# PSUM allocated as one eight-bank tensor, and the second PEER layer's expert-row dot products reading a PSUM copy of the normalised activations

A Trainium2 kernel in raw Bass, reviewed for correctness before it was run.

## The reference

~~~python
import math
import jax, jax.numpy as jnp
from jax import lax
import numpy as np
D_MODEL = 1024
BATCH = 1
SEQ = 512
DEPTH = 2
DEC_BATCH = 8
DEC_SEQ = 8
PAST_LEN = 4096
PAGE_SIZE = 128
ROPE_THETA = 500000.0
NORM_EPS = 1e-6
NEG_INF = -1e30
N_MLA_LAYERS = (DEPTH + 1) // 2
N_SWA_LAYERS = DEPTH // 2
MLA_HEADS = 16
MLA_Q_LORA = 384
MLA_KV_LORA = 256
MLA_NOPE = 64
MLA_ROPE = 32
MLA_V = 64
MLA_QBLK = 128
MLA_SCALE = (MLA_NOPE + MLA_ROPE) ** -0.5
SWA_HEADS = 16
SWA_KV_HEADS = 4
SWA_GROUP = SWA_HEADS // SWA_KV_HEADS
SWA_HEAD_DIM = D_MODEL // SWA_HEADS
SWA_ROT = SWA_HEAD_DIM // 4
SWA_SCALE = SWA_HEAD_DIM ** -0.5
WINDOW = 128
PEER_HEADS = 8
PEER_N_KEYS = 128
PEER_N_EXPERTS = PEER_N_KEYS * PEER_N_KEYS
PEER_TOPK = 16
PEER_KEY_DIM = 256
PEER_HALF = PEER_KEY_DIM // 2
PEER_BLOCK = 64
kernel_name = 'hybrid_mla_swa_peer_adaln_step'
def rmsnorm(x, g):
    xf = x.astype(jnp.float32)
    y = xf * lax.rsqrt(jnp.mean(xf * xf, axis=-1, keepdims=True) + NORM_EPS)
    return (y * g.astype(jnp.float32)).astype(x.dtype)
def rope(x, pos, rot_dim):
    half = rot_dim // 2
    inv_freq = ROPE_THETA ** (-jnp.arange(half, dtype=jnp.float32) * 2.0 / rot_dim)
    ang = pos.astype(jnp.float32)[:, None] * inv_freq[None, :]
    shape = (pos.shape[0],) + (1,) * (x.ndim - 3) + (half,)
    cos = jnp.cos(ang).reshape(shape)
    sin = jnp.sin(ang).reshape(shape)
    xf = x[..., :rot_dim].astype(jnp.float32)
    x1, x2 = xf[..., :half], xf[..., half:]
    rot = jnp.concatenate([x1 * cos - x2 * sin, x2 * cos + x1 * sin], axis=-1).astype(x.dtype)
    return jnp.concatenate([rot, x[..., rot_dim:]], axis=-1)
def modulation(c, w, b):
    m = jax.nn.silu(c) @ w + b
    return jnp.split(m[:, None, :], 6, axis=-1)
def modulate(x, g, shift, scale):
    return rmsnorm(x, g) * (1.0 + scale) + shift
def mla_project(h, pos, w_in, q_norm, kv_norm, w_uq):
    B, T, _ = h.shape
    z = h @ w_in
    cq = rmsnorm(z[..., :MLA_Q_LORA], q_norm)
    ckv = rmsnorm(z[..., MLA_Q_LORA:MLA_Q_LORA + MLA_KV_LORA], kv_norm)
    kpe = rope(z[..., MLA_Q_LORA + MLA_KV_LORA:], pos, MLA_ROPE)
    q = (cq @ w_uq).reshape(B, T, MLA_HEADS, MLA_NOPE + MLA_ROPE)
    q_nope = q[..., :MLA_NOPE]
    q_pe = rope(q[..., MLA_NOPE:], pos, MLA_ROPE)
    return q_nope, q_pe, ckv, kpe
def mla_prompt(h, pos, w_in, q_norm, kv_norm, w_uq, w_uk, w_uv, w_o):
    B, S, _ = h.shape
    q_nope, q_pe, ckv, kpe = mla_project(h, pos, w_in, q_norm, kv_norm, w_uq)
    k_nope = jnp.einsum('bsl,lhn->bshn', ckv, w_uk)
    v = jnp.einsum('bsl,lhd->bshd', ckv, w_uv)
    nb = S // MLA_QBLK
    to_blocks = lambda t: jnp.moveaxis(t.reshape((B, nb, MLA_QBLK) + t.shape[2:]), 1, 0)
    k_pos = jnp.arange(S)
    def block(args):
        qn, qp, n = args
        q_pos = n * MLA_QBLK + jnp.arange(MLA_QBLK)
        s = (jnp.einsum('bqhn,bkhn->bhqk', qn, k_nope)
             + jnp.einsum('bqhr,bkr->bhqk', qp, kpe)).astype(jnp.float32) * MLA_SCALE
        s = jnp.where(k_pos[None, :] <= q_pos[:, None], s, NEG_INF)
        p = jax.nn.softmax(s, axis=-1).astype(v.dtype)
        return jnp.einsum('bhqk,bkhd->bqhd', p, v)
    o = lax.map(block, (to_blocks(q_nope), to_blocks(q_pe), jnp.arange(nb)))
    o = jnp.moveaxis(o, 0, 1).reshape(B, S, MLA_HEADS * MLA_V)
    return o @ w_o, ckv, kpe
def mla_sample(h, pos, cache_ckv, cache_kpe, page_table, w_in, q_norm, kv_norm, w_uq, w_uk, w_uv, w_o):
    DB, T, _ = h.shape
    q_nope, q_pe, ckv, kpe = mla_project(h, pos, w_in, q_norm, kv_norm, w_uq)
    past_ckv = cache_ckv[page_table].reshape(DB, -1, MLA_KV_LORA)
    past_kpe = cache_kpe[page_table].reshape(DB, -1, MLA_ROPE)
    keys_ckv = jnp.concatenate([past_ckv, ckv], axis=1)
    keys_kpe = jnp.concatenate([past_kpe, kpe], axis=1)
    k_pos = jnp.arange(keys_ckv.shape[1])
    q_lat = jnp.einsum('bqhn,lhn->bqhl', q_nope, w_uk)
    s = (jnp.einsum('bqhl,bkl->bhqk', q_lat, keys_ckv)
         + jnp.einsum('bqhr,bkr->bhqk', q_pe, keys_kpe)).astype(jnp.float32) * MLA_SCALE
    s = jnp.where(k_pos[None, :] <= pos[:, None], s, NEG_INF)
    p = jax.nn.softmax(s, axis=-1).astype(keys_ckv.dtype)
    o_lat = jnp.einsum('bhqk,bkl->bqhl', p, keys_ckv)
    o = jnp.einsum('bqhl,lhd->bqhd', o_lat, w_uv).reshape(DB, T, MLA_HEADS * MLA_V)
    return o @ w_o, ckv, kpe
def sink_attention(q, k, v, mask, sinks):
    s = jnp.einsum('nqkgd,nskd->nkgqs', q, k).astype(jnp.float32) * SWA_SCALE
    s = jnp.where(mask[:, None, None], s, NEG_INF)
    sink = jnp.broadcast_to(sinks.astype(jnp.float32).reshape(1, SWA_KV_HEADS, SWA_GROUP, 1, 1),
                            s.shape[:-1] + (1,))
    p = jax.nn.softmax(jnp.concatenate([s, sink], axis=-1), axis=-1)[..., :-1]
    return jnp.einsum('nkgqs,nskd->nqkgd', p.astype(v.dtype), v)
def swa_project(h, pos, w_qkv, b_qkv):
    B, T, _ = h.shape
    z = h @ w_qkv + b_qkv
    nq = SWA_HEADS * SWA_HEAD_DIM
    nk = SWA_KV_HEADS * SWA_HEAD_DIM
    q = z[..., :nq].reshape(B, T, SWA_KV_HEADS, SWA_GROUP, SWA_HEAD_DIM)
    k = z[..., nq:nq + nk].reshape(B, T, SWA_KV_HEADS, SWA_HEAD_DIM)
    v = z[..., nq + nk:].reshape(B, T, SWA_KV_HEADS, SWA_HEAD_DIM)
    return rope(q, pos, SWA_ROT), rope(k, pos, SWA_ROT), v
def swa_prompt(h, pos, w_qkv, b_qkv, sinks, w_o):
    B, S, _ = h.shape
    q, k, v = swa_project(h, pos, w_qkv, b_qkv)
    nb = S // WINDOW
    qb = q.reshape(B * nb, WINDOW, SWA_KV_HEADS, SWA_GROUP, SWA_HEAD_DIM)
    def band(t):
        tb = t.reshape(B, nb, WINDOW, SWA_KV_HEADS, SWA_HEAD_DIM)
        prev = jnp.concatenate([jnp.zeros_like(tb[:, :1]), tb[:, :-1]], axis=1)
        return jnp.concatenate([prev, tb], axis=2).reshape(B * nb, 2 * WINDOW, SWA_KV_HEADS, SWA_HEAD_DIM)
    blk = jnp.arange(nb)[:, None, None]
    q_pos = blk * WINDOW + jnp.arange(WINDOW)[None, :, None]
    k_pos = (blk - 1) * WINDOW + jnp.arange(2 * WINDOW)[None, None, :]
    mask = (k_pos >= 0) & (k_pos <= q_pos) & (q_pos - k_pos < WINDOW)
    mask = jnp.broadcast_to(mask[None], (B,) + mask.shape).reshape(B * nb, WINDOW, 2 * WINDOW)
    o = sink_attention(qb, band(k), band(v), mask, sinks).reshape(B, S, SWA_HEADS * SWA_HEAD_DIM)
    n_buf = min(WINDOW, S)
    return o @ w_o, k[:, S - n_buf:], v[:, S - n_buf:]
def swa_sample(h, pos, buf_k, buf_v, w_qkv, b_qkv, sinks, w_o):
    DB, T, _ = h.shape
    q, k, v = swa_project(h, pos, w_qkv, b_qkv)
    n_buf = buf_k.shape[1]
    k_all = jnp.concatenate([buf_k, k], axis=1)
    v_all = jnp.concatenate([buf_v, v], axis=1)
    k_pos = PAST_LEN - n_buf + jnp.arange(n_buf + T)
    mask = (k_pos[None, :] <= pos[:, None]) & (pos[:, None] - k_pos[None, :] < WINDOW)
    o = sink_attention(q, k_all, v_all, mask[None], sinks).reshape(DB, T, SWA_HEADS * SWA_HEAD_DIM)
    return o @ w_o, k_all[:, -n_buf:], v_all[:, -n_buf:]
def peer(h, w_q, sub_keys, u_tab, v_tab):
    B, T, D = h.shape
    n = B * T
    xt = h.reshape(n, D)
    q = (xt @ w_q).reshape(n, PEER_HEADS, 2, PEER_HALF)
    s = jnp.einsum('nhpd,hpkd->nhpk', q, sub_keys).astype(jnp.float32)
    s_top, i_top = lax.top_k(s, PEER_TOPK)
    cand_s = (s_top[:, :, 0, :, None] + s_top[:, :, 1, None, :]).reshape(n, PEER_HEADS, PEER_TOPK * PEER_TOPK)
    cand_i = (i_top[:, :, 0, :, None] * PEER_N_KEYS + i_top[:, :, 1, None, :]).reshape(n, PEER_HEADS, PEER_TOPK * PEER_TOPK)
    best_s, best_pos = lax.top_k(cand_s, PEER_TOPK)
    experts = jnp.take_along_axis(cand_i, best_pos, axis=-1)
    gates = jax.nn.softmax(best_s, axis=-1).astype(h.dtype)
    pad = (-n) % PEER_BLOCK
    nb = (n + pad) // PEER_BLOCK
    xb = jnp.pad(xt, ((0, pad), (0, 0))).reshape(nb, PEER_BLOCK, D)
    eb = jnp.pad(experts, ((0, pad), (0, 0), (0, 0))).reshape(nb, PEER_BLOCK, PEER_HEADS, PEER_TOPK)
    gb = jnp.pad(gates, ((0, pad), (0, 0), (0, 0))).reshape(nb, PEER_BLOCK, PEER_HEADS, PEER_TOPK)
    def block(args):
        x_b, e_b, g_b = args
        u = u_tab[e_b]
        act = jax.nn.gelu(jnp.einsum('td,thkd->thk', x_b, u), approximate=False)
        return jnp.einsum('thk,thkd->td', g_b * act, v_tab[e_b])
    out = lax.map(block, (xb, eb, gb))
    return out.reshape(nb * PEER_BLOCK, D)[:n].reshape(B, T, D)
def setup_inputs(seed: int = 0) -> dict:
    key = jax.random.key(seed)
    ks = jax.random.split(key, 30)
    def nrm(k, shape, scale):
        return jax.random.normal(k, shape, jnp.float32) * scale
    d = D_MODEL
    n_pages = PAST_LEN // PAGE_SIZE
    used = DEC_BATCH * n_pages
    n_pool = used + max(1, used // 4)
    page_table = jax.random.permutation(ks[0], n_pool)[:used].reshape(DEC_BATCH, n_pages).astype(jnp.int32)
    n_buf = min(WINDOW, PAST_LEN)
    mla_in = MLA_Q_LORA + MLA_KV_LORA + MLA_ROPE
    swa_in = (SWA_HEADS + 2 * SWA_KV_HEADS) * SWA_HEAD_DIM
    return {
        'x_prompt': nrm(ks[1], (BATCH, SEQ, d), 1.0),
        'x_sample': nrm(ks[2], (DEC_BATCH, DEC_SEQ, d), 1.0),
        'cache_mla_ckv': nrm(ks[3], (N_MLA_LAYERS, n_pool, PAGE_SIZE, MLA_KV_LORA), 1.0),
        'cache_mla_kpe': nrm(ks[4], (N_MLA_LAYERS, n_pool, PAGE_SIZE, MLA_ROPE), 1.0),
        'cache_swa_k': nrm(ks[5], (N_SWA_LAYERS, DEC_BATCH, n_buf, SWA_KV_HEADS, SWA_HEAD_DIM), 1.0),
        'cache_swa_v': nrm(ks[6], (N_SWA_LAYERS, DEC_BATCH, n_buf, SWA_KV_HEADS, SWA_HEAD_DIM), 1.0),
        'page_table': page_table,
        'c_prompt': nrm(ks[7], (BATCH, d), 1.0),
        'c_sample': nrm(ks[8], (DEC_BATCH, d), 1.0),
        'ln1_g': 1.0 + nrm(ks[9], (DEPTH, d), 0.02),
        'ln2_g': 1.0 + nrm(ks[10], (DEPTH, d), 0.02),
        'w_mod': nrm(ks[11], (DEPTH, d, 6 * d), 0.5 * d ** -0.5),
        'b_mod': nrm(ks[12], (DEPTH, 6 * d), 0.01),
        'mla_w_in': nrm(ks[13], (N_MLA_LAYERS, d, mla_in), d ** -0.5),
        'mla_q_norm': 1.0 + nrm(ks[14], (N_MLA_LAYERS, MLA_Q_LORA), 0.02),
        'mla_kv_norm': 1.0 + nrm(ks[15], (N_MLA_LAYERS, MLA_KV_LORA), 0.02),
        'mla_w_uq': nrm(ks[16], (N_MLA_LAYERS, MLA_Q_LORA, MLA_HEADS * (MLA_NOPE + MLA_ROPE)), MLA_Q_LORA ** -0.5),
        'mla_w_uk': nrm(ks[17], (N_MLA_LAYERS, MLA_KV_LORA, MLA_HEADS, MLA_NOPE), MLA_KV_LORA ** -0.5),
        'mla_w_uv': nrm(ks[18], (N_MLA_LAYERS, MLA_KV_LORA, MLA_HEADS, MLA_V), MLA_KV_LORA ** -0.5),
        'mla_w_o': nrm(ks[19], (N_MLA_LAYERS, MLA_HEADS * MLA_V, d), (MLA_HEADS * MLA_V) ** -0.5),
        'swa_w_qkv': nrm(ks[20], (N_SWA_LAYERS, d, swa_in), d ** -0.5),
        'swa_b_qkv': nrm(ks[21], (N_SWA_LAYERS, swa_in), 0.01),
        'swa_sinks': nrm(ks[22], (N_SWA_LAYERS, SWA_HEADS), 1.0),
        'swa_w_o': nrm(ks[23], (N_SWA_LAYERS, SWA_HEADS * SWA_HEAD_DIM, d), (SWA_HEADS * SWA_HEAD_DIM) ** -0.5),
        'peer_w_q': nrm(ks[24], (DEPTH, d, PEER_HEADS * PEER_KEY_DIM), d ** -0.5),
        'peer_sub_keys': nrm(ks[25], (DEPTH, PEER_HEADS, 2, PEER_N_KEYS, PEER_HALF), PEER_HALF ** -0.5),
        'peer_u': nrm(ks[26], (DEPTH, PEER_N_EXPERTS, d), d ** -0.5),
        'peer_v': nrm(ks[27], (DEPTH, PEER_N_EXPERTS, d), PEER_HEADS ** -0.5),
        'final_g': 1.0 + nrm(ks[28], (d,), 0.02),
    }
def reference(x_prompt, x_sample, cache_mla_ckv, cache_mla_kpe, cache_swa_k, cache_swa_v, page_table,
              c_prompt, c_sample, ln1_g, ln2_g, w_mod, b_mod,
              mla_w_in, mla_q_norm, mla_kv_norm, mla_w_uq, mla_w_uk, mla_w_uv, mla_w_o,
              swa_w_qkv, swa_b_qkv, swa_sinks, swa_w_o,
              peer_w_q, peer_sub_keys, peer_u, peer_v, final_g):
    pos_p = jnp.arange(x_prompt.shape[1])
    pos_s = PAST_LEN + jnp.arange(x_sample.shape[1])
    x_p, x_s = x_prompt, x_sample
    ckv_p, kpe_p, ckv_s, kpe_s = [], [], [], []
    swk_p, swv_p, swk_s, swv_s = [], [], [], []
    for i in range(DEPTH):
        j = i // 2
        sh1p, sc1p, g1p, sh2p, sc2p, g2p = modulation(c_prompt, w_mod[i], b_mod[i])
        sh1s, sc1s, g1s, sh2s, sc2s, g2s = modulation(c_sample, w_mod[i], b_mod[i])
        hp = modulate(x_p, ln1_g[i], sh1p, sc1p)
        hs = modulate(x_s, ln1_g[i], sh1s, sc1s)
        if i % 2 == 0:
            op, a, b = mla_prompt(hp, pos_p, mla_w_in[j], mla_q_norm[j], mla_kv_norm[j], mla_w_uq[j],
                                  mla_w_uk[j], mla_w_uv[j], mla_w_o[j])
            os_, c, d = mla_sample(hs, pos_s, cache_mla_ckv[j], cache_mla_kpe[j], page_table,
                                   mla_w_in[j], mla_q_norm[j], mla_kv_norm[j], mla_w_uq[j],
                                   mla_w_uk[j], mla_w_uv[j], mla_w_o[j])
            ckv_p.append(a); kpe_p.append(b); ckv_s.append(c); kpe_s.append(d)
        else:
            op, a, b = swa_prompt(hp, pos_p, swa_w_qkv[j], swa_b_qkv[j], swa_sinks[j], swa_w_o[j])
            os_, c, d = swa_sample(hs, pos_s, cache_swa_k[j], cache_swa_v[j],
                                   swa_w_qkv[j], swa_b_qkv[j], swa_sinks[j], swa_w_o[j])
            swk_p.append(a); swv_p.append(b); swk_s.append(c); swv_s.append(d)
        x_p = x_p + g1p * op
        x_s = x_s + g1s * os_
        x_p = x_p + g2p * peer(modulate(x_p, ln2_g[i], sh2p, sc2p), peer_w_q[i], peer_sub_keys[i], peer_u[i], peer_v[i])
        x_s = x_s + g2s * peer(modulate(x_s, ln2_g[i], sh2s, sc2s), peer_w_q[i], peer_sub_keys[i], peer_u[i], peer_v[i])
    y_prompt = rmsnorm(x_p, final_g)
    y_sample = rmsnorm(x_s, final_g)
    return (y_prompt, y_sample,
            jnp.stack(ckv_p), jnp.stack(kpe_p), jnp.stack(ckv_s), jnp.stack(kpe_s),
            jnp.stack(swk_p), jnp.stack(swv_p), jnp.stack(swk_s), jnp.stack(swv_s))
_drawn_inputs = setup_inputs
def setup_inputs(seed=0):
    import zlib
    import numpy as np
    out = dict(_drawn_inputs(seed))
    spreads = {}
    factors = {'cache_mla_ckv': 5.002,
     'cache_mla_kpe': 7.565,
     'ln1_g': 2.765,
     'ln2_g': 4.71,
     'b_mod': 3.744,
     'mla_q_norm': 8.0,
     'mla_kv_norm': 3.013,
     'swa_b_qkv': 6.093,
     'swa_sinks': 8.0,
     'final_g': 2.739}
    for name, (base, spread) in spreads.items():
        noise = np.random.default_rng([zlib.crc32(name.encode()), seed]).standard_normal(out[name].shape)
        drawn = base * np.exp(spread * noise) if base else spread * noise
        out[name] = __import__('jax').numpy.asarray(drawn.astype(out[name].dtype))
    for name, factor in factors.items():
        out[name] = (out[name] * factor).astype(out[name].dtype)
    return out
~~~

## The kernel before

This version passed the check below.

Parts that the change does not touch are left out, as marked.

~~~python
from contextlib import ExitStack, contextmanager
import numpy as np
import concourse.bass as bass
from concourse import mybir
ALU = mybir.AluOpType
ACT = mybir.ActivationFunctionType
F32 = mybir.dt.float32
I32 = mybir.dt.int32
U32 = mybir.dt.uint32
AX_X = mybir.AxisListType.X
P = 128
D = 1024
DC = D // P
SEQ = 512
NTP = SEQ // P
NT = NTP + 1
DB = 8
DS = 8
NS = DB * DS
PAST = 4096
PAGE = 128
NPG = PAST // PAGE
EPS = 1e-6
NEG = -1e30
H = 16
QL, KL, NOPE, ROPE = 384, 256, 64, 32
QH = NOPE + ROPE
MLA_SCALE = float(QH) ** -0.5
HD = 64
KVH = 4
GRP = H // KVH
ROT = HD // 4
SWA_SCALE = float(HD) ** -0.5
SWA_N = (H + 2 * KVH) * HD
PH, NK, TOPK, HALF = 8, 128, 16, 128
HK = PH * TOPK
GP = 4
NG = NPG // GP
RING = 8
SLOTS = HK // RING
PAIRED = HK // 2
RING = 16
HEAD = 8
LAG = 2
START = 1
# ... lines 46 to 67 left out
def build(nc, a, o):
    with ExitStack() as ctx:
        def sbuf(stack, name, shape, dt=F32, side="left"):
            return stack.enter_context(nc.sbuf_tensor(name, shape, dt, side=side))
        live = []
        def sem(name):
            live.append(nc.alloc_semaphore(name=name))
            return live[-1]
        def renew_semaphores():
            with nc.Block() as block:
                @block.gpsimd
                def _(pool):
                    numbers = sorted(s.num for s in live)
                    first = numbers[0]
                    for n, nxt in zip(numbers, numbers[1:] + [None]):
                        if nxt != n + 1:
                            pool.sem_clear(range(first, n + 1))
                            first = nxt
            for s in live:
                nc.release_semaphore(s)
            live.clear()
        sb = lambda name, shape, dt=F32: sbuf(ctx, name, shape, dt)
        bank = [ctx.enter_context(nc.psum_tensor(f"bank{i}", [P, 512], F32)) for i in range(8)]
        x = sb("x", [P, NT, D])
        ident = sb("ident", [P, P])
        mod = [sb("mod_prompt", [P, 3 * D]), None]
        stat = sb("stat", [P, 6])
        rstd = sb("rstd", [P, 4])
        junk = sb("junk", [P, D])
        def tiles(eng, body):
            with eng.Fori(0, NTP) as t:
                body(t, 0)
            body(NTP, 1)
        landed = [nc.alloc_semaphore(name=f"rows_in{i}") for i in range(RING)]
        scratch = nc.dram_tensor("swa_scratch", (DB, DS, H, HD), F32).ap()
        mod_rows = nc.dram_tensor("mod_rows", (DB + 1, 4, 3 * D), F32).ap()
        with nc.sbuf_tensor("cT", [P, DC, DB + 1], F32) as cT:
            setup(nc, a, sbuf, sem, bank, x, ident, cT, stat)
            modulation_rows(nc, a, sbuf, sem, bank, cT, mod_rows)
        kept = ExitStack()
        latent = mla(nc, a, o, sbuf, sem, bank, x, ident, mod, mod_rows, stat, rstd, junk, tiles, kept)
        renew_semaphores()
        peer(nc, a, sbuf, sem, bank, x, ident, mod, mod_rows, stat, rstd, junk, 0, landed, latent)
        kept.close()
        renew_semaphores()
        with sample_modulation(sbuf, mod, 1):
            load_modulation(nc, sem, mod, mod_rows, 2)
            swa(nc, a, o, scratch, sbuf, sem, bank, x, ident, mod, stat, rstd, junk, tiles)
        renew_semaphores()
        with sample_modulation(sbuf, mod, 2):
            load_modulation(nc, sem, mod, mod_rows, 3)
            peer(nc, a, sbuf, sem, bank, x, ident, mod, mod_rows, stat, rstd, junk, 1, landed, None)
            final_norm(nc, a, o, sbuf, sem, x, stat, rstd, junk, tiles)
@contextmanager
def sample_modulation(sbuf, mod, n):
    with ExitStack() as s:
        mod[1] = sbuf(s, f"mod_sample{n}", [P, 3 * D])
        yield
        mod[1] = None
def setup(nc, a, sbuf, sem, bank, x, ident, cT, stat):
    s = ExitStack()
    c9 = sbuf(s, "c9", [DB + 1, D])
    e9 = sbuf(s, "e9", [DB + 1, D])
    loaded, c_in = sem("su_loaded"), sem("su_c_in")
    e_done, silu_done, cT_ps, cT_done = sem("su_e"), sem("su_silu"), sem("su_cT_ps"), sem("su_cT")
    with nc.Block() as block:
        @block.sync
        def _(sp):
            sp.dma_start(c9[0:1, :], a["c_prompt"]).then_inc(c_in, 16)
            sp.dma_start(c9[1:DB + 1, :], a["c_sample"]).then_inc(c_in, 16)
# ... lines 138 to 165 left out
def modulation_rows(nc, a, sbuf, sem, bank, cT, mod_rows):
    s = ExitStack()
    STRIPS = 4
    ROUNDS = 4 * 6 // STRIPS
    N = DB + 1
# ... lines 171 to 181 left out
    with nc.Block() as block:
# ... lines 183 to 228 left out
        def _(act):
            for r in range(ROUNDS):
# ... lines 231 to 233 left out
                for j in range(STRIPS):
                    ls, n, layer, sub = chunk(r * STRIPS + j)
                    act.dma_start(mod_rows[:, ls, n * 512:(n + 1) * 512], rows[strip(j), r, :]).then_inc(S_st, 16)
            act.wait_ge(S_st, 16 * STRIPS * ROUNDS)
    s.close()
def load_modulation(nc, sem, mod, mod_rows, ls, kinds=(0, 1)):
    S_in = sem(f"lm{ls}_in")
    with nc.Block() as block:
        @block.sync
        def _(sp):
            if 0 in kinds:
                sp.dma_start(mod[0][:], mod_rows[0:1, ls, :].to_broadcast([P, 3 * D])).then_inc(S_in, 16)
            if 1 in kinds:
                for half in range(2):
                    sp.dma_start(mod[1][half * NS:(half + 1) * NS, :],
                                 mod_rows[1:DB + 1, ls, :].unsqueeze(1).to_broadcast([DB, DS, 3 * D])).then_inc(S_in, 16)
            sp.wait_ge(S_in, 16 * ((0 in kinds) + 2 * (1 in kinds)))
def rms(nc, rstd, stat, cols, added, count):
    n = cols.stop - cols.start
    nc.gpsimd.tensor_tensor(rstd[:, cols], stat[:, cols], stat[:, 3:4].to_broadcast([P, n]), ALU.add).then_inc(added, 1)
    nc.gpsimd.wait_ge(added, count)
    return nc.gpsimd.tensor_tensor(rstd[:, cols], rstd[:, cols], stat[:, 4:4 + n], ALU.pow)
# ... lines 256 to 260 left out
def rms_of_tiles(nc, rms_inv, squares, stat, squared, added, done):
# ... lines 262 to 264 left out
    nc.gpsimd.tensor_tensor(rms_inv[:], rms_inv[:], stat[:, 4:5].to_broadcast([P, NT]), ALU.pow).then_inc(done, 1)
def norm_steps(nc, ch, x, mod, rstd, h, t, kind):
    ch.step(nc.vector.scalar_tensor_tensor(out=h[:], in0=x[:, t, :], scalar=rstd[:, 0:1], in1=mod[kind][:, D:2 * D],
                                           op0=ALU.mult, op1=ALU.mult))
    ch.step(nc.vector.tensor_tensor(h[:], h[:], mod[kind][:, 0:D], ALU.add))
def mla(nc, a, o, sbuf, sem, bank, x, ident, mod, mod_rows, stat, rstd, junk, tiles, kept):
    ckvS = sbuf(kept, "ckvS", [NS, KL], side="right")
    ckvTS = sbuf(kept, "ckvTS", [P, 2, NS], side="right")
# ... lines 273 to 293 left out
def mla_project(nc, a, o, sbuf, sem, bank, x, ident, mod, stat, rstd, junk, tiles, q, ckv, ckvT, kpe, kT, wuk, wuv):
    s = ExitStack()
    ZN = QL + KL + ROPE
# ... lines 297 to 315 left out
    HB = ROPE // 2
    LAT_AT, PER = 2 + 4, 2 + 4 + 4
    with nc.Block() as block:
# ... lines 319 to 336 left out
        def _(pool):
            nc.gpsimd.memset(rstd[:], 0.0).then_inc(S_1, 1)
            rms_of_tiles(nc, rms_inv, squares, stat, S_xss, S_x2, S_xr)
            def body(t, kind):
                wait_apart(pool, S_zss, 2 * t + 2, (S_1, 1))
                rms(nc, rstd, stat, slice(1, 3), S_add, t + 1).then_inc(S_zr, 1)
                pool.wait_ge(S_dve, t * PER + LAT_AT)
                nc.gpsimd.tensor_copy(ckv[:, t, :], ks[:])
# ... lines 345 to 369 left out
        def _(dve):
# ... lines 371 to 374 left out
            def rotate(src, dst, c, sn, n):
                A, B = ta[:, 0:n, :], tb[:, 0:n, :]
# ... lines 377 to 438 left out
def attend(nc, sbuf, sem, bank, s, tag, rounds, units, scale, prep, v_of, out_of, sink_of=None):
    U = len(units)
    KMAX = max(u["n"] for u in units)
    SB = 3
# ... lines 443 to 456 left out
    PER = sum(len(u["masks"]) + (4 if sink else 2) for u in units)
# ... lines 458 to 676 left out
def project_out(nc, w_o, tag, sbuf, sem, bank, x, ident, mod, junk, n_tiles, o_tok):
# ... lines 678 to 729 left out
    s.close()
def swa(nc, a, o, scratch, sbuf, sem, bank, x, ident, mod, stat, rstd, junk, tiles):
    s = ExitStack()
    o_tok = sbuf(s, "o_tok1", [P, NT, D])
# ... lines 734 to 739 left out
def swa_project(nc, a, o, sbuf, sem, bank, x, ident, mod, stat, rstd, junk, tiles, qkv):
# ... lines 741 to 749 left out
    NR = H + KVH
# ... lines 751 to 754 left out
    HB = ROT // 2
    PER = 2 + 4
    KC, VC, NKV = H * HD, (H + KVH) * HD, KVH * HD
    keep = SEQ - P
    with nc.Block() as block:
# ... lines 760 to 790 left out
        def _(dve):
# ... lines 792 to 798 left out
            def body(t, next_kind):
# ... lines 800 to 804 left out
                for n in range(3):
                    add = nc.vector.tensor_tensor(qkv[:, t, n * 512:(n + 1) * 512], bank[2 + n][:], bq[:, n * 512:(n + 1) * 512], ALU.add)
                    add.then_inc(S_biased, 1) if n == 2 else ch.inc(add)
                dve.wait_ge(S_biased, t + 1 + START)
                v = qkv[:, t, 0:NR * HD].rearrange("p (h r) -> p h r", h=NR)[:, :, 0:ROT]
# ... lines 810 to 902 left out
def swa_sample(nc, a, o, scratch, sbuf, sem, bank, ident, qkv, o_tok):
    s = ExitStack()
    NKV = KVH * HD
    TK = P + DS
# ... lines 907 to 925 left out
    PER = 6
# ... lines 927 to 1024 left out
                    ch.step(nc.vector.tensor_tensor(sc, sc, mask[:], ALU.add))
                    ch.step(nc.vector.tensor_reduce(st[:, 0:1], sc, AX_X, ALU.max))
                    ch.step(nc.vector.tensor_scalar(st[:, 0:1], st[:, 0:1], SWA_SCALE, snk[:], ALU.mult, ALU.max))
                    nc.vector.tensor_scalar(st[:, 1:2], st[:, 0:1], -1.0, None, ALU.mult).then_inc(S_bias, 1)
                    dve.wait_ge(S_ptps, b + 1)
                    ch.inc(nc.vector.tensor_copy(pT[:, 0:P], bank[3][:, 0:P]))
                    nc.vector.tensor_copy(pT[0:DS, P:2 * P], bank[3][0:DS, P:2 * P]).then_inc(S_pt, 1)
                    ch.step(nc.vector.tensor_tensor(st[:, 4:5], st[:, 2:3], st[:, 3:4], ALU.add))
                    ch.step(nc.vector.reciprocal(st[:, 5:6], st[:, 4:5]))
                    dve.wait_ge(S_ops, b + 1 + START)
                    dve.wait_ge(stored[p], i * 16 + START)
                    for g in range(KVH):
                        rows = slice(g * GRP * DS, (g + 1) * GRP * DS)
                        last = nc.vector.tensor_scalar(ow[p][rows, :], bank[4][rows, g * HD:(g + 1) * HD], st[rows, 5:6], None, ALU.mult)
                    last.then_inc(S_o, 1)
                    dve.wait_ge(S_o, b + 1)
                ch.end(2 * PER)
    s.close()
def peer(nc, a, sbuf, sem, bank, x, ident, mod, mod_rows, stat, rstd, junk, layer, landed, latent):
    s = ExitStack()
    n_tiles = NT if latent is None else NTP
    h2 = sbuf(s, f"h2_{layer}", [P, NT, D])
    best = sbuf(s, f"best{layer}", [P, NT, 2 * PH, TOPK])
    key = sbuf(s, f"key{layer}", [P, NT, 2 * PH, TOPK])
    ranks = dict(cand=sbuf(s, f"cand{layer}", [P, TOPK, TOPK]), rest=sbuf(s, f"rest{layer}", [P, TOPK * TOPK]),
                 best=sbuf(s, f"head_best{layer}", [P, TOPK]), place=sbuf(s, f"head_place{layer}", [P, TOPK], U32),
                 all_best=sbuf(s, f"all_best{layer}", [P, HK]), all_places=sbuf(s, f"all_places{layer}", [P, HK], U32))
    if latent is not None:
        load_modulation(nc, sem, mod, mod_rows, 1, kinds=(0,))
    peer_keys(nc, a, sbuf, sem, bank, x, ident, mod, stat, rstd, junk, n_tiles, layer, h2, best, key, ranks)
    peer_rows(nc, a, sbuf, sem, bank, x, ident, mod, junk, stat, layer, h2, best, key, ranks, mod_rows, landed, latent)
    s.close()
def rank_head(nc, ch, settled, halves, ranks, hd):
    def ranked(ins):
        ch.inc(ins)
        wait_apart(ch.eng, ch.done, ch.base + ch.n, settled)
    cand, rest, best, place = ranks["cand"], ranks["rest"], ranks["best"], ranks["place"]
    flat = cand[:].rearrange("p i j -> p (i j)")
    ranked(nc.vector.tensor_tensor(cand[:], halves[0].unsqueeze(2).to_broadcast([P, TOPK, TOPK]),
                                   halves[1].unsqueeze(1).to_broadcast([P, TOPK, TOPK]), ALU.add))
    ranked(nc.vector.max(best[:, 0:8], flat))
    ranked(nc.vector.max_index(place[:, 0:8], best[:, 0:8], flat))
    ranked(nc.vector.match_replace(rest[:], best[:, 0:8], flat, -3e38))
    ranked(nc.vector.max(best[:, 8:16], rest[:]))
    ranked(nc.vector.max_index(place[:, 8:16], best[:, 8:16], rest[:]))
    ch.inc(nc.vector.tensor_copy(ranks["all_best"][:, bass.ds(hd * TOPK, TOPK)], best[:]))
    ch.inc(nc.vector.tensor_copy(ranks["all_places"][:, bass.ds(hd * TOPK, TOPK)], place[:]))
    wait_apart(ch.eng, ch.done, ch.base + ch.n, settled)
def peer_keys(nc, a, sbuf, sem, bank, x, ident, mod, stat, rstd, junk, n_tiles, layer, h2, best, key, ranks):
    tag = f"pk{layer}_"
    s = ExitStack()
    squares = sbuf(s, tag + "squares", [P, n_tiles])
# ... lines 1077 to 1089 left out
    PAIR = 2 * 5 * n_tiles + HEAD
    turned_bank = lambda t, half: bank[2 * (t % 2) + half]
    q_banks = [(bank[1], bank[2]), (bank[5], bank[6])]
    wq = a["peer_w_q"][layer].rearrange("(c p) n -> p c n", p=P)
    skeys = a["peer_sub_keys"][layer].rearrange("h s k d -> (h s) k d")
    with nc.Block() as block:
        @block.sync
# ... lines 1097 to 1141 left out
        def _(dve):
# ... lines 1143 to 1148 left out
            with dve.Fori(0, PH) as i:
                ch.round(i * PAIR + START)
                for p in range(2):
# ... lines 1152 to 1160 left out
                    each(lambda t: nc.vector.max_index(bi[p][:, t, 8:16], bv[p][:, t, 8:16], sc2[:, t, :]))
                    nc.vector.tensor_copy(best[:, 0:n_tiles, bass.ds(2 * i + p, 1), :].rearrange("p t a k -> p t (a k)"), bv[p][:])
                    nc.vector.tensor_copy(key[:, 0:n_tiles, bass.ds(2 * i + p, 1), :].rearrange("p t a k -> p t (a k)"), bi[p][:])
                rank_head(nc, ch, (S_n, 1), [bv[0][:, 0, :], bv[1][:, 0, :]], ranks, i)
                assert ch.n == PAIR
        @block.tensor
        def _(pe):
            for t in range(n_tiles):
# ... lines 1169 to 1171 left out
                for half in range(2):
                    for c in range(4):
                        last = pe.transpose(turned_bank(t, half)[:, c * P:(c + 1) * P],
                                            h2[:, t, (4 * half + c) * P:(4 * half + c + 1) * P], ident[:])
                    last.then_inc(S_hTps, 1)
            pe.wait_ge(S_hT, 2 * n_tiles)
            pe.sem_inc(S_s, START)
            def queries(i, p):
                wide, narrow = q_banks[p]
                pe.wait_ge(w_in[p], (i + 1) * 32)
                pe.transpose(narrow[:, P:2 * P], sk[p][:], ident[:])
                for c in range(DC):
                    last = pe.matmul(wide[:], w[p][:, c, :], hT[:, c, 0:SEQ], start=(c == 0), stop=(c == DC - 1))
                for c in range(DC) if n_tiles == NT else ():
                    last = pe.matmul(narrow[:, 0:P], w[p][:, c, :], hT[:, c, SEQ:NT * P], start=(c == 0), stop=(c == DC - 1))
                last.then_inc(S_qps, 1)
            def scores(i, p):
                pe.wait_ge(S_q, 2 * i + p + 1)
                pe.wait_ge(S_s, 2 * i + p + START)
                for t in range(n_tiles):
                    last = pe.matmul(bank[3 + t // 4][:, (t % 4) * P:(t % 4 + 1) * P], qT[p][:, t * P:(t + 1) * P], skT[p][:],
                                     start=True, stop=True)
                last.then_inc(S_sps, 1)
            queries(0, 0)
            with pe.Fori(0, PH - 1) as i:
                queries(i, 1)
                scores(i, 0)
                queries(i + 1, 0)
                scores(i, 1)
            queries(PH - 1, 1)
            scores(PH - 1, 0)
            scores(PH - 1, 1)
    s.close()
def peer_rows(nc, a, sbuf, sem, bank, x, ident, mod, junk, stat, layer, h2, best, key, ranks, mod_rows, landed, latent=None):
    tag = f"px{layer}_"
    s = ExitStack()
    RG = 8
    RD = 8
    KEEP = 4 * RG
    ALL = NTP * HK + PAIRED
    GROUPS = ALL // RG
    PER_TILE = HK // RG
    DIAG_AT, MIX_AT = 10, 12
    ST = NTP * HK - HK
    row_buf = [sbuf(s, tag + f"rows{i}", [P, D]) for i in range(RING)]
    diag = [sbuf(s, tag + f"d{i}", [P, P]) for i in range(RD)]
    experts = sbuf(s, tag + "experts", [P, NT * HK], I32)
    e = sbuf(s, tag + "e", [P, NT, HK])
    dots = sbuf(s, tag + "dots", [P, KEEP])
    gelus = sbuf(s, tag + "gelus", [P, KEEP])
    coef = sbuf(s, tag + "coef", [P, KEEP])
    esum = sbuf(s, tag + "esum", [P, PH, 1])
    ij = sbuf(s, tag + "ij", [P, 2, HK], U32)
    ijf = sbuf(s, tag + "ijf", [P, 2, HK])
    iota = sbuf(s, tag + "iota", [P, 1, TOPK])
    pair = sbuf(s, tag + "pair", [P, NS])
    num = ijf
    hot = mod[0][:, 0:2 * D].rearrange("p (k i) -> p k i", i=TOPK)
    bvt, bpt = ranks["all_best"], ranks["all_places"]
    u_th = lambda slot: slot if slot < RG else slot // RG * 2 * RG - RG + slot % RG
    v_th = lambda slot: (slot // RG + 1) * 2 * RG + slot % RG if slot < ALL - RG else slot + ALL
    landings = lambda n: 16 * (layer * (2 * ALL // RING) + n // RING + 1)
    names = "u_free v_free gelu coef diag_ready out_step experts_ready rank_step const_in shifted exp_ready gate_step"
    (S_uf, S_vf, S_g, S_c, S_d, S_out, S_ex, S_rank, S_in, S_sub, S_exp, S_gate) = [sem(tag + n) for n in names.split()]
    u_tab, v_tab = a["peer_u"].rearrange("l e d -> (l e) d"), a["peer_v"].rearrange("l e d -> (l e) d")
    offset = bass.IndirectOffsetOnAxis
    HALVES = [(slice(0, NS), 0), (slice(NS, P), PAIRED)]
    PER = HEAD * PH + 2 + 1 + 2 * 3 + 1
    bestv = best[:].rearrange("p t h k -> p (t h) k")
    tile_of = lambda slot: min(slot // HK, NTP)
    gate_s = mod[1][:, 2 * D:3 * D] if latent is None else None
    if latent is not None:
        ckv, ckvT, kpeT, qlT, qpT = latent
        KR = 4
        PC = NG + 1
        PARTS = DB * PC
        n_pool = a["cache_mla_ckv"].shape[1]
        room = sbuf(s, tag + "room", [P, 12032])
        kv = [room[:, i * 1152:(i + 1) * 1152].rearrange("p (j l) -> p j l", j=GP) for i in range(KR)]
        kt = room[:, 4608:6144].rearrange("p (c n) -> p c n", c=3)
        probs, probsT = room[:, 6144:6656], room[:, 6656:7168]
        part = room[:, 7168:9472].rearrange("p (g l) -> p g l", g=PC)
        olat = room[:, 9472:11520].rearrange("p (b l) -> p b l", b=DB)
        mask = room[:, 11520:12032].rearrange("p (b n) -> p b n", b=DB)
        wuv = room[:, 0:2048].rearrange("p (c n) -> p c n", c=2)
        olT = room[:, 2048:4096].rearrange("p (c h n) -> p c h n", c=2, h=H)
        w_o = [room[:, 0:4096].rearrange("p (c n) -> p c n", c=DC), room[:, 4608:8704].rearrange("p (c n) -> p c n", c=DC)]
        otok = room[:, 9472:10496]
        oT = room[:, 10496:11520].rearrange("p (c n) -> p c n", c=DC)
# ... lines 1261 to 1282 left out
        (S_wuv, S_wo0, S_wo1, S_ms, S_gs, S_xss, S_add, S_xr, S_hn, S_hTps, S_hT, S_qps, S_q, S_sps, S_s, S_top, S_nd) = [
            sem(tag + n) for n in names.split()]
        skeys = a["peer_sub_keys"][layer].rearrange("h s k d -> (h s) k d")
        wq_src = a["peer_w_q"][layer].rearrange("(c p) n -> p c n", p=P)
        wo_src = a["mla_w_o"][0].rearrange("(c p) n -> p c n", p=P)
        part_of_page = lambda m: m // NG * PC + m % NG
# ... lines 1289 to 1293 left out
    with nc.Block() as block:
        @block.sync
        def _(sp):
# ... lines 1297 to 1313 left out
            for dst, ls, at in ((gate0_s, 0, 2 * D), (shift_s, 1, 0), (ms, 1, D)):
                for half in range(2):
                    sp.dma_start(dst[half * NS:(half + 1) * NS, :],
                                 mod_rows[1:DB + 1, ls, at:at + D].unsqueeze(1).to_broadcast([DB, DS, D])).then_inc(S_ms, 16)
            sp.dma_start(wuv, a["mla_w_uv"][0].rearrange("(c p) h n -> p c (h n)", p=P)).then_inc(S_wuv, 16)
            sp.wait_ge(S_fin, DB)
# ... lines 1320 to 1323 left out
            for i in range(2 * PH):
                if i == 2:
                    sp.wait_ge(S_hn, 1)
                    for half in range(2):
                        sp.dma_start(ms[half * NS:(half + 1) * NS, :],
                                     mod_rows[1:DB + 1, 1, 2 * D:3 * D].unsqueeze(1).to_broadcast([DB, DS, D])).then_inc(S_gs, 16)
                if i >= 2:
                    sp.wait_ge(S_qps, i - 1)
# ... lines 1332 to 1334 left out
        def _(pool):
            def gather(table, slot, n):
                if n >= RING:
                    freed, slots = released(n - RING)
                    pool.wait_ge(freed, slots)
                pool.indirect_dma_start(row_buf[n % RING][:], None, table, offset(ap=experts[:, slot:slot + 1], axis=0)).then_inc(landed[n % RING], 16)
            def released(n):
                return (S_uf, u_slot[n] + 1) if n in u_slot else (S_vf, v_slot[n] + 1)
            u_slot = {u_th(slot): slot for slot in range(ALL)}
            v_slot = {v_th(slot): slot for slot in range(ALL)}
            for g in range(GROUPS + 1):
                if g < GROUPS:
                    if g % PER_TILE == 0:
                        pool.wait_ge(S_ex, g // PER_TILE + 1)
                    if latent is not None and g == 53:
                        pool.wait_ge(S_xss, 1)
                        nc.gpsimd.tensor_tensor(sq[:, 1:2], sq[:, 0:1], stat[:, 3:4], ALU.add).then_inc(S_add, 1)
                        pool.wait_ge(S_add, 1)
                        nc.gpsimd.tensor_tensor(sq[:, 1:2], sq[:, 1:2], stat[:, 4:5], ALU.pow).then_inc(S_xr, 1)
                    for slot in range(g * RG, (g + 1) * RG):
                        gather(u_tab, slot, u_th(slot))
                if g >= 1:
                    for slot in range((g - 1) * RG, g * RG):
                        gather(v_tab, slot, v_th(slot))
        @block.vector
        def _(dve):
            dve.wait_ge(S_in, 32)
            ch = Chain(dve, S_rank)
            dve.sem_inc(S_rank, PH * HEAD)
            def dot(slot):
                dve.wait_ge(landed[u_th(slot) % RING], landings(u_th(slot)))
                u = row_buf[u_th(slot) % RING]
                nc.vector.scalar_tensor_tensor(out=u[:], in0=u[:], scalar=1.0, in1=h2[:, tile_of(slot), :], op0=ALU.mult, op1=ALU.mult,
                                               accum_out=dots[:, slot % KEEP:slot % KEEP + 1]).then_inc(S_uf, 1)
            def coefs(g):
                t, first = tile_of(g * RG), g * RG % HK
                cols = slice(g * RG % KEEP, g * RG % KEEP + RG)
                dve.wait_ge(S_g, g + 1)
                if g >= KEEP // RG:
                    dve.wait_ge(S_d, RG * (g - KEEP // RG + 1))
                for rows, more in HALVES if t == NTP else [(slice(0, P), 0)]:
                    last = nc.vector.tensor_tensor(coef[rows, cols], gelus[rows, cols], e[rows, t, first + more:first + more + RG], ALU.mult)
                last.then_inc(S_c, 1)
            def rank(t, hd):
                ch.round(t * PER + hd * HEAD)
                rank_head(nc, ch, (S_in, 32), [bestv[:, t * 2 * PH + hd * 2 + half, :] for half in range(2)], ranks, hd)
            def key_numbers(t, half):
                if half == 0:
                    ch.round(t * PER + PH * HEAD)
                    ch.inc(nc.vector.tensor_scalar(ij[:, 0, :], bpt[:], 4, None, ALU.logical_shift_right))
                    ch.step(nc.vector.tensor_scalar(ij[:, 1, :], bpt[:], TOPK - 1, None, ALU.bitwise_and))
                    ch.step(nc.vector.tensor_copy(ijf[:], ij[:]))
                kt_ = key[:, t].rearrange("p (h s) k -> p h s k", s=2)
                pos = ijf[:, half, :].unsqueeze(2).to_broadcast([P, HK, TOPK])
                hotv = hot.rearrange("p (h k) i -> p h k i", h=PH)
                ch.step(nc.vector.tensor_tensor(hot, pos, iota[:].to_broadcast([P, HK, TOPK]), ALU.is_equal))
                ch.step(nc.vector.tensor_tensor(hotv, hotv, kt_[:, :, half, :].unsqueeze(2).to_broadcast([P, PH, TOPK, TOPK]), ALU.mult))
                ch.step(nc.vector.tensor_reduce(num[:, half, :], hot, AX_X, ALU.add))
            def number(t):
# ... lines 1394 to 1398 left out
                assert ch.n == PER - PH * HEAD
                at, base = t * HK, float(layer * NK * NK)
                if t == NTP:
                    for rows, more in HALVES:
                        last = nc.vector.tensor_scalar(experts[rows, at:at + PAIRED], num[rows, 0, more:more + PAIRED], base, None, ALU.add)
                else:
                    last = nc.vector.tensor_scalar(experts[:, at:at + HK], num[:, 0, :], base, None, ALU.add)
                last.then_inc(S_ex, 1)
            def gate(t):
# ... lines 1408 to 1415 left out
            def add(t, g, rows):
                dve.wait_ge(S_vf, min(HK * (t + 1), ALL))
                if t:
                    dve.wait_ge(S_out, 3 * t)
# ... lines 1420 to 1461 left out
            def sample_step(now):
# ... lines 1463 to 1471 left out
                if now == ST + 40:
# ... lines 1473 to 1475 left out
                    dve.wait_ge(S_nd, 1)
                    nc.vector.tensor_tensor(h2[:, NTP, :], h2[:, NTP, :], shift_s, ALU.add).then_inc(S_hn, 1)
                i, off = half_at(now)
                if i >= 1 and off == 1:
# ... lines 1480 to 1532 left out
        def _(act):
# ... lines 1534 to 1537 left out
            def gelu(g):
                cols = slice(g * RG % KEEP, g * RG % KEEP + RG)
                act.wait_ge(S_uf, RG * (g + 1))
                nc.scalar.activation(gelus[:, cols], dots[:, cols], ACT.Gelu).then_inc(S_g, 1)
            def diagonal(slot):
# ... lines 1543 to 1549 left out
            def latent_step(k):
# ... lines 1551 to 1570 left out
                if i == 3:
                    r, cols = (P, GP * P) if g < NG else (NS, P)
                    act.wait_ge(S_ptps, n + 1)
                    if n:
                        act.wait_ge(S_pps, n)
                    nc.scalar.copy(probsT[0:r, 0:cols], bank[6][0:r, 0:cols]).then_inc(S_pt, 1)
            def sample_step(now):
# ... lines 1578 to 1593 left out
                if now == ST + 24:
                    act.wait_ge(S_sx, 1)
                    nc.scalar.activation(h2[:, NTP, :], x[:, NTP, :], ACT.Square, scale=D ** -0.5, accum_out=sq[:, 0:1]).then_inc(S_xss, 1)
                if now == ST + 44:
                    act.wait_ge(S_hTps, 1)
                    nc.scalar.copy(hT[:, 0:4, :], bank[2][:].rearrange("p (c n) -> p c n", c=4))
                    nc.scalar.copy(hT[:, 4:8, :], bank[3][:].rearrange("p (c n) -> p c n", c=4)).then_inc(S_hT, 1)
                i, off = half_at(now)
                if off == 0 and i >= 0:
                    if i < 2 * PH:
                        act.wait_ge(S_qps, i + 1)
                        if i >= 2:
                            act.wait_ge(S_sps, i - 1)
                        nc.scalar.copy(skT[i % 2], bank[4 + i % 2][:, P:2 * P])
                        nc.scalar.copy(qT[i % 2], bank[4 + i % 2][:, 0:P]).then_inc(S_q, 1)
                    if i >= 1:
                        act.wait_ge(S_sps, i)
                        if i >= 3:
                            act.wait_ge(S_top, i - 2)
                        nc.scalar.copy(sc[(i - 1) % 2], bank[6 + (i - 1) % 2][:, 0:P]).then_inc(S_s, 1)
                if now == ST + 106:
                    exps(NTP)
            exps(0)
            for now in range(ALL + MIX_AT + 1):
                if 0 <= now - DIAG_AT < ALL:
                    diagonal(now - DIAG_AT)
                if now % RG == 0 and RG <= now <= ALL:
                    gelu(now // RG - 1)
                t, at = divmod(now, HK)
                if t + 1 < (NT if latent is None else NTP) and at == 92:
                    exps(t + 1)
                if latent is not None:
                    for k in latent_steps(now):
                        latent_step(k)
                    sample_step(now)
        @block.tensor
        def _(pe):
            def mix(slot):
                t, first = tile_of(slot), slot % HK == 0
                last = slot % HK == HK - 1 or slot == ALL - 1
                m = P if t < NTP else NS
                if first and t:
                    pe.wait_ge(S_out, 3 * (t - 1) + 2)
                pe.wait_ge(S_d, slot + 1)
                pe.wait_ge(landed[v_th(slot) % RING], landings(v_th(slot)))
                d, v = diag[slot % RD], row_buf[v_th(slot) % RING]
                pe.matmul(bank[0][0:m, :], d[:, 0:m], v[:, 0:512], start=first, stop=last)
                pe.matmul(bank[1][0:m, :], d[:, 0:m], v[:, 512:D], start=first, stop=last).then_inc(S_vf, 1)
            def latent_step(k):
                n, i = divmod(k, 4)
                b, g = divmod(n, PC)
                if i == 0 and n < PARTS and g < NG:
                    m = b * NG + g
                    page = kv[m % KR]
# ... lines 1648 to 1652 left out
                    last.then_inc(S_ktps, 1)
                if i == 1 and n < PARTS:
                    if g < NG:
                        pe.wait_ge(S_kt, b * NG + g + 1)
                        out, k0, k1, k2 = bank[5][:], kt[:, 0, :], kt[:, 1, :], kt[0:ROPE, 2, :]
                    else:
                        out, k0, k1, k2 = bank[5][:, 0:NS], ckvT[:, 0, :], ckvT[:, 1, :], kpeT[:]
                    pe.matmul(out, qlT[:, 0, b, :], k0, start=True, stop=False)
                    pe.matmul(out, qlT[:, 1, b, :], k1, start=False, stop=False)
                    pe.matmul(out, qpT[:, b, :], k2, start=False, stop=True).then_inc(S_sc, 1)
                if i == 2 and n >= 1:
                    b, g = divmod(n - 1, PC)
                    pe.wait_ge(S_pt, n)
                    if n >= 2:
                        pe.wait_ge(S_pd, n - 1)
                    if g < NG:
                        page = kv[(b * NG + g) % KR]
                        for j in range(GP):
                            last = pe.matmul(bank[7][:, 0:KL], probsT[:, j * P:(j + 1) * P], page[:, j, 0:KL], start=(j == 0), stop=(j == GP - 1))
                    else:
                        last = pe.matmul(bank[7][:, 0:KL], probsT[0:NS, 0:P], ckv[:], start=True, stop=True)
                    last.then_inc(S_pps, 1)
# ... lines 1675 to 1682 left out
            def sample_step(now):
# ... lines 1684 to 1703 left out
                for at, n, landed in ((10, 1, S_wo1), (16, 0, S_wo0)) if latent is not None else ():
                    if now == ST + at:
                        pe.wait_ge(S_oT, 1)
                        pe.wait_ge(landed, 16)
                        for c in range(DC):
                            last = pe.matmul(bank[4 - n][:], oT[:, c, :], w_o[n][:, c, :], start=(c == 0), stop=(c == DC - 1))
# ... lines 1710 to 1739 left out
    s.close()
def final_norm(nc, a, o, sbuf, sem, x, stat, rstd, junk, tiles):
    s = ExitStack()
    g = sbuf(s, "fn_g", [P, D])
    y = [sbuf(s, f"fn_y{i}", [P, D]) for i in range(2)]
    S_in, S_ss, S_r, S_dve, S_st, S_add = [sem("fn_" + n) for n in "gain_in x_ss x_rms dve_step stored added".split()]
    with nc.Block() as block:
# ... lines 1747 to 1762 left out
        def _(pool):
            for t in range(NT):
                pool.wait_ge(S_ss, t + 1)
                pool.wait_ge(S_dve, t)
                rms(nc, rstd, stat, slice(0, 1), S_add, t + 1).then_inc(S_r, 1)
        @block.vector
        def _(dve):
# ... lines 1770 to 1777 left out
def constants():
    f = np.float32
    c = {"k_ident": np.eye(P, dtype=f), "k_iota": np.tile(np.arange(TOPK, dtype=f), (P, 1)).reshape(P, 1, TOPK)}
    r = np.arange(P)
    c["k_pair"] = np.tile(np.eye(NS, dtype=f), (2, 1))
# ... lines 1783 to 1801 left out
_INS = ['x_prompt', 'x_sample', 'cache_mla_ckv', 'cache_mla_kpe', 'cache_swa_k', 'cache_swa_v', 'page_table',
# ... lines 1803 to 1805 left out
_OUTS = [('y_p', (1, SEQ, D)), ('y_s', (DB, DS, D)), ('ckv_p', (1, 1, SEQ, KL)), ('kpe_p', (1, 1, SEQ, ROPE)),
         ('ckv_s', (1, DB, DS, KL)), ('kpe_s', (1, DB, DS, ROPE)), ('swk_p', (1, 1, P, KVH, HD)),
         ('swv_p', (1, 1, P, KVH, HD)), ('swk_s', (1, DB, P, KVH, HD)), ('swv_s', (1, DB, P, KVH, HD))]
def kernel(**inputs):
# ... lines 1810 to 1814 left out
    args = {name: nc.dram_tensor(f"in_{name}", v.shape, mybir.dt.from_np(v.dtype), kind="ExternalInput").ap()
            for name, v in arrays.items()}
    outs = {name: nc.dram_tensor(f"out_{name}", shape, F32, kind="ExternalOutput").ap() for name, shape in _OUTS}
# ... lines 1818 to 1821 left out
~~~

## The change

In the second PEER layer, banks 2 to 5 are idle while expert rows are gathered and mixed. ScalarE copies each token tile of `h2` into one of two bank pairs, and the VectorE dot product takes its second operand from there. The dot then has one SBUF tensor input instead of two, so it should stop competing with GpSimd, which generates the gather descriptors, for the shared SBUF read interface. The eight banks become slices of one PSUM tensor so that a pair can be read as a single 1024-column operand.

~~~diff
--- before.py
+++ after.py
@@ -86,9 +86,10 @@
             for s in live:
                 nc.release_semaphore(s)
             live.clear()
         sb = lambda name, shape, dt=F32: sbuf(ctx, name, shape, dt)
-        bank = [ctx.enter_context(nc.psum_tensor(f"bank{i}", [P, 512], F32)) for i in range(8)]
+        psum = ctx.enter_context(nc.psum_tensor("bank", [P, 8, 512], F32))
+        bank = [psum[:, i, :] for i in range(8)]
         x = sb("x", [P, NT, D])
         ident = sb("ident", [P, P])
         mod = [sb("mod_prompt", [P, 3 * D]), None]
         stat = sb("stat", [P, 6])
@@ -106,18 +107,18 @@
             modulation_rows(nc, a, sbuf, sem, bank, cT, mod_rows)
         kept = ExitStack()
         latent = mla(nc, a, o, sbuf, sem, bank, x, ident, mod, mod_rows, stat, rstd, junk, tiles, kept)
         renew_semaphores()
-        peer(nc, a, sbuf, sem, bank, x, ident, mod, mod_rows, stat, rstd, junk, 0, landed, latent)
+        peer(nc, a, sbuf, sem, bank, x, ident, mod, mod_rows, stat, rstd, junk, 0, landed, psum, latent)
         kept.close()
         renew_semaphores()
         with sample_modulation(sbuf, mod, 1):
             load_modulation(nc, sem, mod, mod_rows, 2)
             swa(nc, a, o, scratch, sbuf, sem, bank, x, ident, mod, stat, rstd, junk, tiles)
         renew_semaphores()
         with sample_modulation(sbuf, mod, 2):
             load_modulation(nc, sem, mod, mod_rows, 3)
-            peer(nc, a, sbuf, sem, bank, x, ident, mod, mod_rows, stat, rstd, junk, 1, landed, None)
+            peer(nc, a, sbuf, sem, bank, x, ident, mod, mod_rows, stat, rstd, junk, 1, landed, psum, None)
             final_norm(nc, a, o, sbuf, sem, x, stat, rstd, junk, tiles)
 @contextmanager
 def sample_modulation(sbuf, mod, n):
     with ExitStack() as s:
@@ -1039,9 +1040,9 @@
                     last.then_inc(S_o, 1)
                     dve.wait_ge(S_o, b + 1)
                 ch.end(2 * PER)
     s.close()
-def peer(nc, a, sbuf, sem, bank, x, ident, mod, mod_rows, stat, rstd, junk, layer, landed, latent):
+def peer(nc, a, sbuf, sem, bank, x, ident, mod, mod_rows, stat, rstd, junk, layer, landed, psum, latent):
     s = ExitStack()
     n_tiles = NT if latent is None else NTP
     h2 = sbuf(s, f"h2_{layer}", [P, NT, D])
     best = sbuf(s, f"best{layer}", [P, NT, 2 * PH, TOPK])
@@ -1051,9 +1052,9 @@
                  all_best=sbuf(s, f"all_best{layer}", [P, HK]), all_places=sbuf(s, f"all_places{layer}", [P, HK], U32))
     if latent is not None:
         load_modulation(nc, sem, mod, mod_rows, 1, kinds=(0,))
     peer_keys(nc, a, sbuf, sem, bank, x, ident, mod, stat, rstd, junk, n_tiles, layer, h2, best, key, ranks)
-    peer_rows(nc, a, sbuf, sem, bank, x, ident, mod, junk, stat, layer, h2, best, key, ranks, mod_rows, landed, latent)
+    peer_rows(nc, a, sbuf, sem, bank, x, ident, mod, junk, stat, layer, h2, best, key, ranks, mod_rows, landed, psum, latent)
     s.close()
 def rank_head(nc, ch, settled, halves, ranks, hd):
     def ranked(ins):
         ch.inc(ins)
@@ -1201,9 +1202,9 @@
             queries(PH - 1, 1)
             scores(PH - 1, 0)
             scores(PH - 1, 1)
     s.close()
-def peer_rows(nc, a, sbuf, sem, bank, x, ident, mod, junk, stat, layer, h2, best, key, ranks, mod_rows, landed, latent=None):
+def peer_rows(nc, a, sbuf, sem, bank, x, ident, mod, junk, stat, layer, h2, best, key, ranks, mod_rows, landed, psum, latent=None):
     tag = f"px{layer}_"
     s = ExitStack()
     RG = 8
     RD = 8
@@ -1238,8 +1239,10 @@
     HALVES = [(slice(0, NS), 0), (slice(NS, P), PAIRED)]
     PER = HEAD * PH + 2 + 1 + 2 * 3 + 1
     bestv = best[:].rearrange("p t h k -> p (t h) k")
     tile_of = lambda slot: min(slot // HK, NTP)
+    wide = [psum[:, 2 + 2 * i:4 + 2 * i, :].rearrange("p b n -> p (b n)") for i in range(2)]
+    S_wide = sem(tag + "h_wide")
     gate_s = mod[1][:, 2 * D:3 * D] if latent is None else None
     if latent is not None:
         ckv, ckvT, kpeT, qlT, qpT = latent
         KR = 4
@@ -1362,10 +1365,13 @@
             ch = Chain(dve, S_rank)
             dve.sem_inc(S_rank, PH * HEAD)
             def dot(slot):
                 dve.wait_ge(landed[u_th(slot) % RING], landings(u_th(slot)))
-                u = row_buf[u_th(slot) % RING]
-                nc.vector.scalar_tensor_tensor(out=u[:], in0=u[:], scalar=1.0, in1=h2[:, tile_of(slot), :], op0=ALU.mult, op1=ALU.mult,
+                u, t = row_buf[u_th(slot) % RING], tile_of(slot)
+                if latent is None and slot % HK == 0:
+                    dve.wait_ge(S_wide, t + 1)
+                h = wide[t % 2] if latent is None else h2[:, t, :]
+                nc.vector.scalar_tensor_tensor(out=u[:], in0=u[:], scalar=1.0, in1=h, op0=ALU.mult, op1=ALU.mult,
                                                accum_out=dots[:, slot % KEEP:slot % KEEP + 1]).then_inc(S_uf, 1)
             def coefs(g):
                 t, first = tile_of(g * RG), g * RG % HK
                 cols = slice(g * RG % KEEP, g * RG % KEEP + RG)
@@ -1612,8 +1618,16 @@
                             act.wait_ge(S_top, i - 2)
                         nc.scalar.copy(sc[(i - 1) % 2], bank[6 + (i - 1) % 2][:, 0:P]).then_inc(S_s, 1)
                 if now == ST + 106:
                     exps(NTP)
+            def widen(t):
+                if t >= 2:
+                    act.wait_ge(S_uf, HK * (t - 1))
+                nc.scalar.copy(wide[t % 2][:, 0:512], h2[:, t, 0:512])
+                nc.scalar.copy(wide[t % 2][:, 512:D], h2[:, t, 512:D]).then_inc(S_wide, 1)
+            if latent is None:
+                widen(0)
+                widen(1)
             exps(0)
             for now in range(ALL + MIX_AT + 1):
                 if 0 <= now - DIAG_AT < ALL:
                     diagonal(now - DIAG_AT)
@@ -1621,8 +1635,10 @@
                     gelu(now // RG - 1)
                 t, at = divmod(now, HK)
                 if t + 1 < (NT if latent is None else NTP) and at == 92:
                     exps(t + 1)
+                if latent is None and 1 <= t <= NTP - 1 and at == 12:
+                    widen(t + 1)
                 if latent is not None:
                     for k in latent_steps(now):
                         latent_step(k)
                     sample_step(now)
~~~

## The check

The check is the build for the chip, then a run in the instruction-level simulator with its race detector on. The run must end, and the outputs must be finite and agree with the reference within bounds. The ways it can end:

A. it passes
B. a data race: two accesses to the same memory (SBUF, PSUM or DRAM) that nothing orders, a PSUM bank conflict among them
C. a semaphore race: a wait that different increments can meet, or an increment or clear that is not ordered with a wait and can change what the wait sees
D. deadlock or hang: instructions wait on each other for ever, whether the build finds the cycle, the simulator stops, or the run times out
E. NaN or inf turns up in an output or on the way
F. wrong values: finite, but they differ from the reference by more than the check allows
G. a read of memory that was never written or still holds another tile's data, or an access out of bounds
H. the build refuses the kernel: no space, an operand or instruction that the hardware rules do not allow, or a check of the builder such as low-precision accumulation
I. the chip stops the program with an error

## The review, before the run

**Reuse of the two PSUM buffers.** `wide[t % 2]` covers banks 2–3 for even tiles and 4–5 for odd tiles. ScalarE writes it in `widen`, and VectorE reads it in `dot`.
- The write-after-read guard is `act.wait_ge(S_uf, HK * (t - 1))`. `S_uf` rises once per dot, in slot order.
- `widen(2)` waits for 128, which means tile 0 is finished. `widen(3)` waits for 256 (tile 1 finished) and `widen(4)` for 384 (tile 2 finished). Each threshold is exactly the last reader of the pair about to be overwritten.

**Read after write.** `S_wide` rises once per tile, on the second of the two copies. The first copy precedes it on the same in-order engine, a form the file already uses for `hT` and `S_hT`. `dot` waits for `t + 1` at slots 0, 128, 256, 384 and 512. `widen` runs for tiles 0 and 1 up front and for tiles 2, 3 and 4 at `now` = 140, 268 and 396. That gives five increments for five waits. Later dots of a tile follow the wait in program order.

**Deadlock.** At `now` = 136, ScalarE's `gelu(16)` already waits for `S_uf` ≥ 136, so the wait for 128 at 140 adds nothing. The same holds at 268 (264 against 256) and at 396 (392 against 384). VectorE needs `S_wide` = 3 only at slot 256, long after ScalarE can pass step 140. The diagonals and mixes before that step need dots and gathers only slightly beyond slot 128. The first two `widen` calls wait for nothing from `dot`.

**Bank conflicts.** In this layer `mix` writes banks 0 and 1 only. The visible users of the other banks are the latent steps and `sample_step`, which the ScalarE loop calls only when `latent is not None`. While VectorE reads one pair, ScalarE can write only the other. `peer_keys` used banks 0–6 in an earlier Block. The code already depends on the barrier between Blocks: `load_modulation` ends with its own wait and later readers of `mod` have no wait on `S_in`.

**Source data.** With `n_tiles = NT`, all five tiles of `h2` are produced in `peer_keys`. The visible writes to `h2` inside `peer_rows` belong to the latent path. All 128 rows and 1024 columns are copied, so no unwritten PSUM is read.

**Operand rules.** The dot has one SBUF input, one PSUM input, an immediate scalar and fp32 output. The Trainium skill's PSUM page permits one PSUM tensor input per VectorE instruction. The skill's SBUF page also reports VectorE reads that continue into the next bank of the same partition. Each ScalarE write is 512 fp32, which is one bank at a 4-byte dtype. `psum[:, 2:4, :]` merges to a contiguous 1024 columns.

**The allocation.** `[P, 8, 512]` fp32 is 16 KiB per partition, the same total as before. `psum[:, i, :]` is a `[P, 512]` view at bank i, so matmul outputs and their zero regions keep the same bank geometry. Visible uses such as `bank[2][:].rearrange(...)` and `turned_bank(t, half)[:, ...]` work on a view as on a tensor.

**Plumbing.** `psum` sits before `latent` in both signatures and in every call. `S_wide` is also allocated in layer 0, where nothing uses it, and is cleared harmlessly by `renew_semaphores`. SBUF use is unchanged.

**Numerics.** The copies are fp32 to fp32, and the product and accumulation are unchanged.

**Least trusted place.** The replacement of eight tensors by views of one deserves the least trust. Some omitted line could use a bank in a way a view does not support, or a checker could be coarser within one tensor. SBUF tensors such as `room` are already shared by slices across engines, which argues against the second worry. The omitted body of `add` is a smaller unknown, but its visible waits suggest a separate scratch buffer rather than `h2`.

Chances: A 0.87, B 0.04, C 0.01, D 0.02, E 0.005, F 0.01, G 0.01, H 0.03, I 0.005.

Forecast: A

## The result

The version passed the check. It also gave the right result on a Trainium2 chip.

## Why

The version passed with the race detector on, and the result was right on a chip. No earlier failing try is shown, so the slips below are worked out from the code and marked "not run".

**Two bank pairs over five tiles.** `wide[t % 2]` puts tiles 0, 2 and 4 in banks 2–3 and tiles 1 and 3 in banks 4–5. ScalarE writes a pair and VectorE reads it, so a pair may be refilled only after the dots of the tile it held. `act.wait_ge(S_uf, HK * (t - 1))` asks for 128, 256 and 384 before `widen(2)`, `widen(3)` and `widen(4)`. `S_uf` rises once per dot in slot order, so these counts mark the end of tiles 0, 1 and 2.

The position of the call gives the same protection. In trip `now` = 136, `gelu(16)` waits for `S_uf` at 136, before `widen(2)` in trip 140. The explicit wait is therefore already met when it is reached.

**Fill before read.** The first copy of a pair carries no increment and the second carries `.then_inc(S_wide, 1)`. ScalarE runs in order, the file uses the same form for `hT`, and the race detector accepted it. Increments come before the loop (tiles 0 and 1) and in trips 140, 268 and 396. The five waits, for 1 to 5, stand at slots 0, 128, 256, 384 and 512.

The bound `1 <= t <= NTP - 1` is exact:
- Had it stopped one tile sooner, `S_wide` would end at 4 and the dot at slot 512 would wait for ever (not run).
- Had it run one tile further, trip 524 would call `widen(5)`, and `h2` has only five tiles (not run).

**No cycle.** In code order, `widen(2)` in ScalarE's trip 140 comes after the dots it needs have been awaited. VectorE first needs its increment at slot 256. A threshold of `HK * t` would have broken this (not run):
1. ScalarE would stop in trip 140 waiting for 256, after `diagonal(130)`. `diagonal(131)` belongs to trip 141.
2. `mix(131)` would then never run.
3. The gather of V row 139 reuses the buffer of V row 131, so GpSimd would stop there.
4. By then U rows only up to slot 151 have been issued, so `S_uf` cannot exceed 152.

**Banks.** While VectorE reads one pair, ScalarE fills the other, and `mix` writes only banks 0 and 1. The printed ScalarE loop calls the steps that use higher banks only when `latent is not None`, and the new reads and copies happen only when it is `None`; the matching calls on TensorE and VectorE are left out above. `peer_keys` used these banks in an earlier Block.

**One allocation.** `[P, 8, 512]` in fp32 is 16 KiB per partition, all of PSUM, so it can only start at the first bank, and each `psum[:, i, :]` is exactly one bank. Every matmul output thus still lies within one bank, with that bank as its zero region. Rows of a length other than 512 could have moved these boundaries.

**Operand and values.** The dot now has one SBUF tensor and one PSUM tensor. The Trainium skill's page "PSUM — Partial Sum Buffer" allows at most one PSUM tensor input per VectorE instruction and says a second is read as zeros with no error. Taking both operands of the dot from PSUM would, by that page, give wrong dots on a chip (not run). The copies are fp32 to fp32 over all 128 rows and 1024 columns, so the products keep their values and nothing unwritten is read.

**Not settled.** The evidence gives no timing, so it does not show whether the dots or the gathers became faster. The body of `add` and the rest of the VectorE schedule are left out above; only the two good runs speak for them.

## On a chip

The simulator pass, whose race detector covers PSUM bank conflicts, found no accesses of two engines to one bank and quadrant that nothing orders; their overlap, the Trainium skill's page "PSUM — Partial Sum Buffer" says, raises an error and can return wrong data. The pass says nothing sure about speed. Here the code keeps the engines on different bank pairs, and the chip run gave the right result; no chip timing is shown.

## The review in hindsight

The forecast of A was right. The deciding step was the count of reuse: "Each threshold is exactly the last reader of the pair about to be overwritten." It was joined to the observation that `gelu(16)` already waits for 136 before trip 140, which closes both the race and the deadlock with the same numbers.

The count of five increments against five waits closed the end of the loop, where a bound one short would leave a wait unmet. The worry about eight tensors becoming views of one was rightly ranked as the largest remainder, since lines that use the banks are left out. The review argued it from totals and geometry; it could have closed the placement fully by noting that a 16 KiB tensor has only one possible start.

## What to carry to other kernels

When an operand moves into a pair of reused buffers, list each refill with the count it waits for and the last reader that count stands for, then check that the waiter is not itself needed to reach that count. Count increments against waits through the last, short tile, since a loop bound one short leaves a wait unmet there. When separate PSUM banks become slices of one tensor, check that every slice still falls on a whole bank and that a VectorE instruction still takes only one tensor from PSUM.
